# Output projection split in two: the delta-rule half of the first two feature blocks issued inside the MLA attention loop on banks 6 and 7, with a separate load semaphore for that half of the weight

A Trainium2 kernel in raw Bass, reviewed for correctness before it was run.

## The reference

~~~python
import math
import jax, jax.numpy as jnp
from jax import lax
import numpy as np
D_MODEL = 1024
BATCH = 1
SEQ = 256
DEPTH = 1
DEC_BATCH = 1
DEC_SEQ = 64
PAST_LEN = 256
CHUNK = 64
EPS = 1e-6
GDN_HEADS = 4
GDN_DK = 128
GDN_DV = 128
CONV_W = 4
GDN_QK = GDN_HEADS * GDN_DK
GDN_VW = GDN_HEADS * GDN_DV
CONV_DIM = 2 * GDN_QK + GDN_VW
MLA_HEADS = 4
Q_RANK = 384
KV_RANK = 256
NOPE_DIM = 128
ROPE_DIM = 64
V_DIM = 128
QK_DIM = NOPE_DIM + ROPE_DIM
ROPE_THETA = 10000.0
Q_BLOCK = 128
MIX_WIDTH = GDN_VW + MLA_HEADS * V_DIM
IN_WIDTH = CONV_DIM + GDN_VW + 2 * GDN_HEADS + Q_RANK + KV_RANK + ROPE_DIM
N_MEM = 256
MEM_HEADS = 4
MEM_HEAD_DIM = 128
N_EXPERTS = 32
TOP_K = 4
D_FF = D_MODEL
SWIGLU_ALPHA = 1.702
SWIGLU_LIMIT = 7.0
MOE_BLOCK = 128
kernel_name = 'hybrid_gdn_mla_memxattn_moe_stream_step'
F32 = jnp.float32
def rms_norm(x, gain):
    xf = x.astype(F32)
    y = xf * lax.rsqrt(jnp.mean(xf * xf, axis=-1, keepdims=True) + EPS)
    return (y * gain.astype(F32)).astype(x.dtype)
def l2_norm(x):
    xf = x.astype(F32)
    return xf * lax.rsqrt(jnp.sum(xf * xf, axis=-1, keepdims=True) + EPS)
def rope(x, pos):
    half = ROPE_DIM // 2
    inv = ROPE_THETA ** (-jnp.arange(half, dtype=F32) / half)
    ang = pos.astype(F32)[:, None] * inv[None, :]
    cos = jnp.cos(ang)[:, None, :]
    sin = jnp.sin(ang)[:, None, :]
    xf = x.astype(F32)
    x1, x2 = xf[..., :half], xf[..., half:]
    return jnp.concatenate([x1 * cos - x2 * sin, x2 * cos + x1 * sin], axis=-1).astype(x.dtype)
def causal_conv(u, past, w):
    S = u.shape[1]
    upad = jnp.concatenate([past.astype(u.dtype), u], axis=1)
    out = upad[:, 0:S] * w[0]
    for j in range(1, CONV_W):
        out = out + upad[:, j:j + S] * w[j]
    return jax.nn.silu(out), upad[:, upad.shape[1] - (CONV_W - 1):]
def gated_delta_rule(q, k, v, g, beta, s0, chunk):
    B, S, H, DK = q.shape
    DV = v.shape[-1]
    N = S // chunk
    q = l2_norm(q) * (DK ** -0.5)
    k = l2_norm(k)
    v = v.astype(F32)
    def blocks(t):
        return t.reshape(B, N, chunk, H, t.shape[-1]).transpose(1, 0, 3, 2, 4)
    qc, kc, vc = blocks(q), blocks(k), blocks(v)
    gc = g.astype(F32).reshape(B, N, chunk, H).transpose(1, 0, 3, 2)
    bc = beta.astype(F32).reshape(B, N, chunk, H).transpose(1, 0, 3, 2)
    gcum = jnp.cumsum(gc, axis=-1)
    tril = jnp.tril(jnp.ones((chunk, chunk), bool))
    strict = jnp.tril(jnp.ones((chunk, chunk), bool), -1)
    diff = gcum[..., :, None] - gcum[..., None, :]
    decay = jnp.where(tril, jnp.exp(jnp.where(tril, diff, 0.0)), 0.0)
    kb = kc * bc[..., None]
    vb = vc * bc[..., None]
    m = jnp.where(strict, jnp.einsum('nbhid,nbhjd->nbhij', kb, kc) * decay, 0.0)
    eye = jnp.eye(chunk, dtype=F32)
    tinv = lax.linalg.triangular_solve(eye + m, jnp.broadcast_to(eye, m.shape), left_side=True, lower=True)
    u = tinv @ vb
    w = tinv @ (kb * jnp.exp(gcum)[..., None])
    qk = jnp.where(tril, jnp.einsum('nbhid,nbhjd->nbhij', qc, kc) * decay, 0.0)
    def step(state, xs):
        q_i, k_i, u_i, w_i, qk_i, g_i = xs
        v_new = u_i - w_i @ state
        out = (q_i * jnp.exp(g_i)[..., None]) @ state + qk_i @ v_new
        g_last = g_i[..., -1]
        k_dec = k_i * jnp.exp(g_last[..., None] - g_i)[..., None]
        state = state * jnp.exp(g_last)[..., None, None] + jnp.einsum('bhld,bhle->bhde', k_dec, v_new)
        return state, out
    s_final, outs = lax.scan(step, s0.astype(F32), (qc, kc, u, w, qk, gcum))
    o = outs.transpose(1, 0, 3, 2, 4).reshape(B, S, H, DV)
    return o, s_final
def block_causal_attention(q, k, v, q_pos, k_pos):
    B, Sq, H, _ = q.shape
    qb = min(Q_BLOCK, Sq)
    nb = Sq // qb
    qs = q.reshape(B, nb, qb, H, q.shape[-1]).transpose(1, 0, 2, 3, 4)
    ps = q_pos.reshape(nb, qb)
    k_chunk = k_pos // CHUNK
    def one(args):
        qi, pi = args
        s = jnp.einsum('bqhd,bkhd->bhqk', qi, k).astype(F32)
        mask = k_chunk[None, :] <= (pi // CHUNK)[:, None]
        s = jnp.where(mask[None, None], s, -jnp.inf)
        pr = jax.nn.softmax(s, axis=-1).astype(v.dtype)
        return jnp.einsum('bhqk,bkhd->bqhd', pr, v)
    out = lax.map(one, (qs, ps))
    return out.transpose(1, 0, 2, 3, 4).reshape(B, Sq, H, v.shape[-1])
def memory_kv(mem, mem_norm, w_mk, w_mv, mk_norm):
    B = mem.shape[0]
    m = rms_norm(mem, mem_norm)
    k = rms_norm((m @ w_mk).reshape(B, N_MEM, MEM_HEADS, MEM_HEAD_DIM), mk_norm)
    v = (m @ w_mv).reshape(B, N_MEM, MEM_HEADS, MEM_HEAD_DIM)
    return k, v
def moe_ffn(h, w_router, b_router, w_gu, b_gu, w_down, b_down):
    T, D = h.shape
    logits = (h @ w_router + b_router).astype(F32)
    top_val, top_idx = lax.top_k(logits, TOP_K)
    gate = jax.nn.softmax(top_val, axis=-1)
    n_assign = T * TOP_K
    flat_e = top_idx.reshape(-1).astype(jnp.int32)
    flat_tok = jnp.arange(n_assign, dtype=jnp.int32) // TOP_K
    order = jnp.argsort(flat_e)
    e_sorted = flat_e[order]
    tok_sorted = flat_tok[order]
    gate_sorted = gate.reshape(-1)[order]
    counts = jnp.zeros((N_EXPERTS,), jnp.int32).at[flat_e].add(1)
    padded = (counts + MOE_BLOCK - 1) // MOE_BLOCK * MOE_BLOCK
    pad_end = jnp.cumsum(padded)
    pad_start = pad_end - padded
    start = jnp.cumsum(counts) - counts
    dest = pad_start[e_sorted] + jnp.arange(n_assign, dtype=jnp.int32) - start[e_sorted]
    n_blocks = -(-n_assign // MOE_BLOCK) + N_EXPERTS
    row_tok = jnp.full((n_blocks * MOE_BLOCK,), T, jnp.int32).at[dest].set(tok_sorted)
    h_pad = jnp.concatenate([h, jnp.zeros((1, D), h.dtype)], axis=0)
    rows = h_pad[row_tok].reshape(n_blocks, MOE_BLOCK, D)
    block_e = jnp.minimum(jnp.searchsorted(pad_end, jnp.arange(n_blocks, dtype=jnp.int32) * MOE_BLOCK, side='right'), N_EXPERTS - 1)
    def expert_block(args):
        xb, e = args
        gu = xb @ w_gu[e] + b_gu[e]
        gt = jnp.minimum(gu[:, :D_FF], SWIGLU_LIMIT)
        up = jnp.clip(gu[:, D_FF:], -SWIGLU_LIMIT, SWIGLU_LIMIT)
        act = gt * jax.nn.sigmoid(SWIGLU_ALPHA * gt) * (up + 1.0)
        return act @ w_down[e] + b_down[e]
    y_rows = lax.map(expert_block, (rows, block_e)).reshape(n_blocks * MOE_BLOCK, D)
    y = y_rows[dest] * gate_sorted[:, None].astype(h.dtype)
    return jax.ops.segment_sum(y, tok_sorted, num_segments=T)
def trunk_layer(x, lat_past, kpe_past, s0, conv_past, mem_k, mem_v, p):
    B, S, D = x.shape
    P = lat_past.shape[1]
    q_pos = P + jnp.arange(S, dtype=jnp.int32)
    k_pos = jnp.arange(P + S, dtype=jnp.int32)
    h = rms_norm(x, p['norm_mix'])
    proj = h @ p['w_in']
    idx = [int(i) for i in np.cumsum([CONV_DIM, GDN_VW, GDN_HEADS, GDN_HEADS, Q_RANK, KV_RANK])]
    u, z, a, b, cq, ckv, kpe = jnp.split(proj, idx, axis=-1)
    uc, conv_new = causal_conv(u, conv_past, p['conv_w'])
    qg = uc[..., :GDN_QK].reshape(B, S, GDN_HEADS, GDN_DK)
    kg = uc[..., GDN_QK:2 * GDN_QK].reshape(B, S, GDN_HEADS, GDN_DK)
    vg = uc[..., 2 * GDN_QK:].reshape(B, S, GDN_HEADS, GDN_DV)
    beta = jax.nn.sigmoid(b.astype(F32))
    g = -jnp.exp(p['a_log'].astype(F32)) * jax.nn.softplus(a.astype(F32) + p['dt_bias'].astype(F32))
    o_gdn, s_new = gated_delta_rule(qg, kg, vg, g, beta, s0, min(CHUNK, S))
    o_gdn = rms_norm(o_gdn.astype(x.dtype), p['gdn_norm']) * jax.nn.silu(z.reshape(B, S, GDN_HEADS, GDN_DV))
    c_q = rms_norm(cq, p['q_a_norm'])
    q = rms_norm((c_q @ p['w_qb']).reshape(B, S, MLA_HEADS, QK_DIM), p['q_norm'])
    q = jnp.concatenate([q[..., :NOPE_DIM], rope(q[..., NOPE_DIM:], q_pos)], axis=-1)
    lat_new = rms_norm(ckv, p['kv_a_norm'])
    kpe_new = rope(rms_norm(kpe, p['k_rope_norm'])[:, :, None, :], q_pos)[:, :, 0, :]
    lat_all = jnp.concatenate([lat_past.astype(x.dtype), lat_new], axis=1)
    kpe_all = jnp.concatenate([kpe_past.astype(x.dtype), kpe_new], axis=1)
    Sk = P + S
    kv = (lat_all @ p['w_kvb']).reshape(Sk and B, Sk, MLA_HEADS, NOPE_DIM + V_DIM)
    k_nope = rms_norm(kv[..., :NOPE_DIM], p['k_nope_norm'])
    v_mla = kv[..., NOPE_DIM:]
    k_mla = jnp.concatenate([k_nope, jnp.broadcast_to(kpe_all[:, :, None, :], (B, Sk, MLA_HEADS, ROPE_DIM))], axis=-1)
    o_mla = block_causal_attention(q * (QK_DIM ** -0.5), k_mla, v_mla, q_pos, k_pos)
    mix = jnp.concatenate([o_gdn.reshape(B, S, GDN_VW), o_mla.reshape(B, S, MLA_HEADS * V_DIM)], axis=-1)
    x = x + mix @ p['w_out']
    h = rms_norm(x, p['norm_mem'])
    qm = rms_norm((h @ p['w_mq']).reshape(B, S, MEM_HEADS, MEM_HEAD_DIM), p['mq_norm']) * (MEM_HEAD_DIM ** -0.5)
    sm = jnp.einsum('bqhd,bkhd->bhqk', qm, mem_k.astype(x.dtype)).astype(F32)
    pm = jax.nn.softmax(sm, axis=-1).astype(x.dtype)
    om = jnp.einsum('bhqk,bkhd->bqhd', pm, mem_v.astype(x.dtype))
    x = x + om.reshape(B, S, MEM_HEADS * MEM_HEAD_DIM) @ p['w_mo']
    h = rms_norm(x, p['norm_ffn'])
    y = moe_ffn(h.reshape(B * S, D), p['w_router'], p['b_router'], p['w_gu'], p['b_gu'], p['w_down'], p['b_down'])
    x = x + y.reshape(B, S, D)
    return x, lat_new, kpe_new, s_new.astype(s0.dtype), conv_new
def setup_inputs(seed: int = 0) -> dict:
    key = jax.random.key(seed)
    ks = iter(jax.random.split(key, 48))
    def nrm(shape, scale):
        return jax.random.normal(next(ks), shape, F32) * scale
    def gain(n):
        return 1.0 + nrm((DEPTH, n), 0.02)
    L = DEPTH
    dt = jnp.exp(jax.random.uniform(next(ks), (L, GDN_HEADS), F32, math.log(1e-3), math.log(1e-1)))
    dt_bias = dt + jnp.log(-jnp.expm1(-dt))
    a_log = jnp.log(jax.random.uniform(next(ks), (L, GDN_HEADS), F32, 1.0, 16.0))
    return {
        'x_prompt': nrm((BATCH, SEQ, D_MODEL), 1.0),
        'x_sample': nrm((DEC_BATCH, DEC_SEQ, D_MODEL), 1.0),
        'cache_kv_latent': nrm((L, DEC_BATCH, PAST_LEN, KV_RANK), 1.0),
        'cache_k_rope': nrm((L, DEC_BATCH, PAST_LEN, ROPE_DIM), 1.0),
        'state_gdn': nrm((L, DEC_BATCH, GDN_HEADS, GDN_DK, GDN_DV), 0.1),
        'state_conv': nrm((L, DEC_BATCH, CONV_W - 1, CONV_DIM), 1.0),
        'cache_mem_k': nrm((L, DEC_BATCH, N_MEM, MEM_HEADS, MEM_HEAD_DIM), 1.0),
        'cache_mem_v': nrm((L, DEC_BATCH, N_MEM, MEM_HEADS, MEM_HEAD_DIM), 1.0),
        'mem_prompt': nrm((BATCH, N_MEM, D_MODEL), 1.0),
        'norm_mix': gain(D_MODEL),
        'w_in': nrm((L, D_MODEL, IN_WIDTH), D_MODEL ** -0.5),
        'conv_w': nrm((L, CONV_W, CONV_DIM), CONV_W ** -0.5),
        'a_log': a_log,
        'dt_bias': dt_bias,
        'gdn_norm': gain(GDN_DV),
        'q_a_norm': gain(Q_RANK),
        'w_qb': nrm((L, Q_RANK, MLA_HEADS * QK_DIM), Q_RANK ** -0.5),
        'kv_a_norm': gain(KV_RANK),
        'w_kvb': nrm((L, KV_RANK, MLA_HEADS * (NOPE_DIM + V_DIM)), KV_RANK ** -0.5),
        'q_norm': gain(QK_DIM),
        'k_nope_norm': gain(NOPE_DIM),
        'k_rope_norm': gain(ROPE_DIM),
        'w_out': nrm((L, MIX_WIDTH, D_MODEL), MIX_WIDTH ** -0.5),
        'norm_mem': gain(D_MODEL),
        'mem_norm': gain(D_MODEL),
        'w_mq': nrm((L, D_MODEL, MEM_HEADS * MEM_HEAD_DIM), D_MODEL ** -0.5),
        'w_mk': nrm((L, D_MODEL, MEM_HEADS * MEM_HEAD_DIM), D_MODEL ** -0.5),
        'w_mv': nrm((L, D_MODEL, MEM_HEADS * MEM_HEAD_DIM), D_MODEL ** -0.5),
        'mq_norm': gain(MEM_HEAD_DIM),
        'mk_norm': gain(MEM_HEAD_DIM),
        'w_mo': nrm((L, MEM_HEADS * MEM_HEAD_DIM, D_MODEL), (MEM_HEADS * MEM_HEAD_DIM) ** -0.5),
        'norm_ffn': gain(D_MODEL),
        'w_router': nrm((L, D_MODEL, N_EXPERTS), D_MODEL ** -0.5),
        'b_router': nrm((L, N_EXPERTS), 0.01),
        'w_gu': nrm((L, N_EXPERTS, D_MODEL, 2 * D_FF), D_MODEL ** -0.5),
        'b_gu': nrm((L, N_EXPERTS, 2 * D_FF), 0.01),
        'w_down': nrm((L, N_EXPERTS, D_FF, D_MODEL), D_FF ** -0.5),
        'b_down': nrm((L, N_EXPERTS, D_MODEL), 0.01),
    }
def reference(x_prompt, x_sample, cache_kv_latent, cache_k_rope, state_gdn, state_conv, cache_mem_k, cache_mem_v,
              mem_prompt, norm_mix, w_in, conv_w, a_log, dt_bias, gdn_norm, q_a_norm, w_qb, kv_a_norm, w_kvb,
              q_norm, k_nope_norm, k_rope_norm, w_out, norm_mem, mem_norm, w_mq, w_mk, w_mv, mq_norm, mk_norm,
              w_mo, norm_ffn, w_router, b_router, w_gu, b_gu, w_down, b_down):
    yp, ys = x_prompt, x_sample
    bp = x_prompt.shape[0]
    dt = x_prompt.dtype
    p_lat, p_kpe, p_s, p_conv, p_mk, p_mv = [], [], [], [], [], []
    s_lat, s_kpe, s_s, s_conv = [], [], [], []
    for l in range(DEPTH):
        p = {
            'norm_mix': norm_mix[l], 'w_in': w_in[l], 'conv_w': conv_w[l], 'a_log': a_log[l],
            'dt_bias': dt_bias[l], 'gdn_norm': gdn_norm[l], 'q_a_norm': q_a_norm[l], 'w_qb': w_qb[l],
            'kv_a_norm': kv_a_norm[l], 'w_kvb': w_kvb[l], 'q_norm': q_norm[l], 'k_nope_norm': k_nope_norm[l],
            'k_rope_norm': k_rope_norm[l], 'w_out': w_out[l], 'norm_mem': norm_mem[l], 'w_mq': w_mq[l],
            'mq_norm': mq_norm[l], 'w_mo': w_mo[l], 'norm_ffn': norm_ffn[l], 'w_router': w_router[l],
            'b_router': b_router[l], 'w_gu': w_gu[l], 'b_gu': b_gu[l], 'w_down': w_down[l], 'b_down': b_down[l],
        }
        mk, mv = memory_kv(mem_prompt, mem_norm[l], w_mk[l], w_mv[l], mk_norm[l])
        yp, lat, kpe, s_fin, cv = trunk_layer(
            yp, jnp.zeros((bp, 0, KV_RANK), dt), jnp.zeros((bp, 0, ROPE_DIM), dt),
            jnp.zeros((bp, GDN_HEADS, GDN_DK, GDN_DV), dt), jnp.zeros((bp, CONV_W - 1, CONV_DIM), dt), mk, mv, p)
        p_lat.append(lat); p_kpe.append(kpe); p_s.append(s_fin); p_conv.append(cv); p_mk.append(mk); p_mv.append(mv)
        ys, lat2, kpe2, s_fin2, cv2 = trunk_layer(
            ys, cache_kv_latent[l], cache_k_rope[l], state_gdn[l], state_conv[l], cache_mem_k[l], cache_mem_v[l], p)
        s_lat.append(lat2); s_kpe.append(kpe2); s_s.append(s_fin2); s_conv.append(cv2)
    return (yp, ys, jnp.stack(p_lat), jnp.stack(p_kpe), jnp.stack(p_s), jnp.stack(p_conv), jnp.stack(p_mk),
            jnp.stack(p_mv), jnp.stack(s_lat), jnp.stack(s_kpe), jnp.stack(s_s), jnp.stack(s_conv))
_drawn_inputs = setup_inputs
def setup_inputs(seed=0):
    import zlib
    import numpy as np
    out = dict(_drawn_inputs(seed))
    spreads = {}
    factors = {'q_a_norm': 8.0,
     'kv_a_norm': 3.003,
     'q_norm': 5.65,
     'k_nope_norm': 5.731,
     'k_rope_norm': 3.582,
     'norm_mem': 4.374,
     'mem_norm': 2.823,
     'mq_norm': 4.954,
     'mk_norm': 2.893,
     'b_gu': 8.0,
     'b_down': 22.473,
     'gdn_norm': 2.82,
     'norm_ffn': 3.298,
     'b_router': 5.263}
    for name, (base, spread) in spreads.items():
        noise = np.random.default_rng([zlib.crc32(name.encode()), seed]).standard_normal(out[name].shape)
        drawn = base * np.exp(spread * noise) if base else spread * noise
        out[name] = __import__('jax').numpy.asarray(drawn.astype(out[name].dtype))
    for name, factor in factors.items():
        out[name] = (out[name] * factor).astype(out[name].dtype)
    return out
~~~

## The kernel before

This version passed the check below.

Parts that the change does not touch are left out, as marked.

~~~python
from contextlib import ExitStack
import numpy as np
import concourse.bass as bass
from concourse import mybir
F32 = mybir.dt.float32
BF16 = mybir.dt.bfloat16
I32 = mybir.dt.int32
ALU = mybir.AluOpType
ACT = mybir.ActivationFunctionType
AX = mybir.AxisListType.X
P = 128
D = 1024
KD = D // P
SEQ, DEC, PAST = 256, 64, 256
T = SEQ + DEC
TB = (T + P - 1) // P
CH = 64
NC = T // CH
CONV_DIM, CW = 1536, 4
NU, NZ = CONV_DIM // P, 4
H, HD = 4, 128
Q_RANK, KV_RANK, ROPE = 384, 256, 64
QK = HD + ROPE
IN_W = 2760
AB0 = (NU + NZ) * P
CL0 = AB0 + 2 * H
CLW = Q_RANK + KV_RANK + ROPE
NKEY = SEQ + PAST + DEC
NMEM = 256
E, TOPK, FF = 32, 4, 1024
SLOTS = 64
EPS = 1e-6
ALPHA, LIMIT = 1.702, 7.0
NEG = -1e30
BIG = 3e38
XTRA = T // SLOTS - 1
LIST = 32
LEVELS = (1, 2, 4, 8, 16, 32)
C_ID, C_ONE, C_MH, C_EP, C_US, C_U, C_LV, C_IO, C_COS, C_SIN, C_AM, C_E3, C_TH, C_EV, C_I2 = (
    0, 128, 256, 257, 260, 388, 452, 836, 1156, 1252, 1348, 1476, 1508, 1512, 1520)
C_HEAD, C_N = 260, 1584
# ... lines 42 to 70 left out
def trunk_kernel(nc, x_prompt, x_sample, cache_kv_latent, cache_k_rope, state_gdn, state_conv, cache_mem_k,
# ... lines 72 to 76 left out
    with ctx:
        def sb(name, cols, dt=F32, parts=P):
            return ctx.enter_context(nc.sbuf_tensor(name, [parts, cols], dt))
        sems = {}
        def sem(name):
            if name not in sems:
                sems[name] = ctx.enter_context(nc.semaphore(name))
            return sems[name]
        ONCE = {
# ... lines 86 to 97 left out
        NORM = {"x": 0, "mem": KD}
        ATT = {"mla": 0, "mem": H * TB}
        W = sb("weights", 24576)
        VK = sb("stream", 12288)
        V, KV = VK[:, 0:8192], VK[:, 8192:12288]
        KT = KV[:, 2816:4096]
        RH = sb("small_weights", 6912)
        R, HM = RH[:, 0:4352], RH[:, 4352:6912]
        W2 = sb("more_weights", 4 * FF)
        X = sb("x", TB * D)
        XS = sb("scaled", TB * D)
        CO = sb("const", C_N)
        GN = sb("gain_rows", 768)
        GC = sb("gain_cols", 64)
        SM = sb("stats", 480)
        PS = [ctx.enter_context(nc.psum_tensor(f"bank{i}", [P, 512], F32)) for i in range(8)]
# ... lines 114 to 141 left out
        UW = SEQ + DEC + 2 * (CW - 1)
        CU = SEQ + DEC + CW - 1
# ... lines 144 to 168 left out
        GROUPS = [(0, 4), (4, 8), (8, 10)]
# ... lines 170 to 174 left out
        MT, KQ = units(3840, W), units(4480, W)
# ... lines 176 to 214 left out
        wmo_sb = W[:, 4096:8192].rearrange("p (k n) -> p k n", k=4)
        xT = XS[:, 0:KD * T].rearrange("p (k t) -> p k t", k=KD)
        xraw = W2[:, 0:KD * T].rearrange("p (k t) -> p k t", k=KD)
        rstd_rows = W2[:, KD * T:KD * T + T]
        rstd_diag = W2[:, KD * T + T:KD * T + T + TB * P].rearrange("p (b i) -> p b i", b=TB)
# ... lines 220 to 226 left out
        GT, TILES, SLOTN, TURN = 4, 6, 9, 3
# ... lines 228 to 256 left out
        S = KT[:, 716:908].bitcast(BF16).rearrange("p (b a s) -> p b a s", b=TB, a=2)
# ... lines 258 to 276 left out
        RING = [("u", f) for f in (4, 5, 6, 7, 0, 1, 2, 3)] + [("ab", 0)] + [("u", f) for f in range(8, 12)] + \
            [("z", h) for h in range(NZ)] + [("cl", 0), ("cl", 1)] + [("vt", g) for g in range(3)] + \
            [("cl", 2), ("cl", 3), ("clp", 0)]
        CONVS = [f for kind, f in RING if kind == "u"]
        def ring_at(kind, i):
            return RING.index((kind, i))
        PB, QB = (2, 3, 7), (4, 5, 6)
        mla_units, mem_units = [], []
        for b in range(TB):
            for h in range(H):
                rows = P if b < 2 else DEC
                qs = slice(b * P, b * P + rows)
                ks = slice(0, (b + 1) * P) if b < 2 else slice(SEQ, NKEY)
                vs = [vk[:, i, h * P:(h + 1) * P] for i in range(b + 1)] if b < 2 else \
                    [vk[:, 2, h * P:(h + 1) * P], vk[:, 3, h * P:(h + 1) * P], vk[0:DEC, 4, h * P:(h + 1) * P]]
                mla_units.append((rows, [(qTn[:, h, qs], kT[:, h, ks]), (qTr[:, h, qs], kpeT[:, ks])],
                                  ks.stop - ks.start, b < 2, vs, hT[:, H + h, qs]))
        for b in range(TB):
            for h in range(H):
                rows = P if b < 2 else DEC
                qs = slice(b * P, b * P + rows)
                km, vm = (km_p, vm_p) if b < 2 else (km_s, vm_s)
                mem_units.append((rows, [(qmT[:, h, qs], km[:, h, :])], NMEM, False,
                                  [vm[:, i, h * P:(h + 1) * P] for i in range(2)], om[:, h, qs]))
        CS_AT, WQ_AT = 2, 7
        KVB = [(4, 6), (5, 7), (0, 1), (4, 7), (5, 6)]
        KTB = (2, 2, 2, 3, 5)
        X2_AT, MO_AT, X3T_AT = 0, {8: (0, 0), 9: (0, 1), 12: (1, 0), 13: (1, 1)}, 11
        CHAIN = [("pj", 0), ("pj", 1), ("cv", 0), ("pj", 2), ("si", 0), ("cv", 1), ("pj", 3), ("si", 1), ("cv", 2),
                 ("pj", 4), ("ms", 0), ("si", 2), ("cv", 3), ("pj", 5), ("si", 3), ("tables", 0), ("sq", 0), ("sq", 1), ("cv", 4),
                 ("pj", 6), ("ss", 0), ("rs", 0), ("sq", 2), ("ss", 1), ("rs", 1), ("sq", 3), ("nm", 0), ("cv", 5),
                 ("pj", 7), ("ss", 2), ("rs", 2), ("ss", 3), ("rs", 3), ("nm", 1), ("si", 4), ("cv", 6), ("nm", 2),
                 ("pj", 8), ("si", 5), ("cv", 7), ("nm", 3),
                 ("pj", 9), ("si", 6), ("si", 7), ("tables", 1), ("ab_in", 0), ("sq", 4), ("sq", 5), ("ab_g", 0),
                 ("pj", 10), ("ss", 4), ("rs", 4), ("sq", 6), ("ss", 5), ("rs", 5), ("sq", 7), ("gcum", 0), ("nm", 4),
                 ("nm", 5), ("gbc", 0),
                 ("pj", 11), ("ss", 6), ("rs", 6), ("ss", 7), ("rs", 7), ("dec", 0), ("nm", 6), ("nm", 7), ("dec_b", 0),
                 ("pj", 12), ("kq", 0), ("kq", 1), ("kq", 2), ("kt", 0), ("kt", 1), ("kt", 2), ("cm", 1),
                 ("pj", 13), ("t0", 0), ("t0", 1), ("t0", 2), ("cv", 8), ("si", 8),
                 ("p", 1, 0), ("p", 1, 1), ("p", 1, 2), ("cm", 2), ("pja", 14),
                 ("q", 1, 0), ("q", 1, 1), ("q", 1, 2), ("pjb", 14), ("cv", 9), ("si", 9),
                 ("p", 2, 0), ("p", 2, 1), ("p", 2, 2), ("cm", 3), ("pja", 15),
                 ("q", 2, 0), ("q", 2, 1), ("q", 2, 2), ("pjb", 15), ("cv", 10), ("si", 10),
                 ("p", 3, 0), ("p", 3, 1), ("p", 3, 2), ("cm", 4), ("pja", 16),
                 ("q", 3, 0), ("q", 3, 1), ("q", 3, 2), ("pjb", 16), ("cv", 11), ("si", 11),
                 ("p", 4, 0), ("p", 4, 1), ("p", 4, 2), ("cm", 5), ("pja", 17),
                 ("q", 4, 0), ("q", 4, 1), ("q", 4, 2), ("pjb", 17), ("kneg", 0),
                 ("p", 5, 0), ("p", 5, 1), ("p", 5, 2), ("pja", 18),
                 ("q", 5, 0), ("q", 5, 1), ("q", 5, 2), ("pjb", 18), ("qg", 0), ("kd", 0),
# ... lines 326 to 333 left out
        INSIDE = CHAIN[-5:]
        taken_at = [({"b": "out", "q": "q_norm", "k": "k_norm"}[m[0]], m[1]) for m in CHAIN if len(m) == 2 and m[0] in ("b", "q", "k")]
        used_at = [m for m in CHAIN if m[0] in ("out", "q_norm", "k_norm")]
        HEAD_NORMS = [used_at.index(m) for m in taken_at]
        def sums_so_far(step):
            squared = [m for m in CHAIN[:CHAIN.index(step) + 1]
                       if (len(m) == 2 and m[0] in ("b", "q", "k")) or (m[0] in ("pj", "pjb", "pjm") and RING[m[1]][0] in ("cl", "clp"))]
            return len(squared)
        block = ctx.enter_context(nc.Block())
        @block.sync
        def _(sp):
            def load(dst, src, name):
                sp.dma_start(dst, src).then_inc(sem(name), 16)
            def k_major(w, k0, k1):
                return w[k0 * P:k1 * P, :].rearrange("(k p) n -> p k n", p=P)
            def b_major(a):
# ... lines 350 to 356 left out
            def first_tiles(t0, t1):
                for t in range(t0, t1):
                    load(slot_sb[t], tile_rows(t // TILES, t % TILES, True), f"ld_slot{t}")
            for b in range(2):
                load(x3[:, b, :], x_prompt[0][b * P:(b + 1) * P, :], f"ld_x{b}")
            load(x3[0:DEC, 2, :], x_sample[0], "ld_x2")
            for n in range(2):
                load(wqk_sb[:, 4 * n:4 * n + 4, 512:1024], k_major(w_in[0][:, 512:1024], 4 * n, 4 * n + 4), f"ld_win0{'ab'[n]}")
            load(CO[:, C_HEAD:C_N], consts[:, C_HEAD:C_N], "ld_const")
            load(wqk_sb[:, :, 0:512], k_major(w_in[0][:, 0:512], 0, KD), "ld_win1")
            load(mem3, b_major(mem_prompt[0]), "ld_mem")
            load(wab_sb, k_major(w_in[0][:, AB0:AB0 + 2 * H], 0, KD), "ld_win1")
            load(wv_sb, k_major(w_in[0][:, 1024:CONV_DIM], 0, KD), "ld_win2")
            for src, c0, n in ((kv_a_norm, 0, 256), (q_norm, 256, 192), (k_rope_norm, 448, 64), (mk_norm, 512, 128),
                               (b_router, 640, 32), (dt_bias, 672, 4), (a_log, 676, 4)):
                load(GN[:, c0:c0 + n], src.broadcast_to([P, n]), "ld_gn")
            load(wz_sb, k_major(w_in[0][:, CONV_DIM:AB0], 0, KD), "ld_win3")
            load(wcl_sb, k_major(w_in[0][:, CL0:IN_W], 0, KD), "ld_win3")
            load(wqb_sb, k_major(w_qb[0], 0, 3), "ld_wq")
            load(wkvb_sb, k_major(w_kvb[0], 0, 2), "ld_wq")
            load(c_ffn2.rearrange("p (m i) -> p m i", i=2), norm_ffn[0].rearrange("(m p i) -> p m i", p=P, i=2), "ld_wr")
            sp.wait_ge(*at("conv_tr"))
            load(kcache, b_major(cache_mem_k[0, 0].rearrange("t h d -> t (h d)")), "ld_state")
            sp.wait_ge(sem("rows_tr"), KD)
            sp.wait_ge(*at("x1_sq"))
            sp.wait_ge(*at("x2_sq"))
            load(gstate[:, 1, :].rearrange("p (h v) -> p h v", h=H), state_gdn[0, 0].rearrange("h k v -> k h v"),
                 "ld_state")
            load(lat_past, b_major(cache_kv_latent[0, 0]), "ld_state")
            load(kpe_past, b_major(cache_k_rope[0, 0]), "ld_state")
            sp.wait_ge(sem("pj_ev"), ring_at("u", 11) + 1)
            load(wmk_sb, k_major(w_mk[0], 0, KD), "ld_wmk")
            sp.wait_ge(sem("pj_ev"), ring_at("z", NZ - 1) + 1)
            load(wmv_sb, k_major(w_mv[0], 0, KD), "ld_wmv")
            sp.wait_ge(*at("lat_ready"))
            sp.dma_start(b_major(p_lat[0, 0]), cl[:, 0:2, 384:640]).then_inc(sem("st_lat"), 16)
            sp.dma_start(s_lat[0, 0], cl[0:DEC, 2, 384:640]).then_inc(sem("st_lat"), 16)
            sp.wait_ge(*at("kpe_ready"))
            sp.dma_start(b_major(p_kpe[0, 0]), cl[:, 0:2, 640:704]).then_inc(sem("st_lat"), 16)
            sp.dma_start(s_kpe[0, 0], cl[0:DEC, 2, 640:704]).then_inc(sem("st_lat"), 16)
            sp.wait_ge(sem("km_tr"), 2)
            load(vm_s, b_major(cache_mem_v[0, 0].rearrange("t h d -> t (h d)")), "ld_vcache")
            sp.wait_ge(sem("state_new"), 4)
            sp.dma_start(p_s[0, 0].rearrange("h k v -> k h v"), gstate[:, 0, :].rearrange("p (h v) -> p h v", h=H))\
              .then_inc(sem("st_state"), 16)
            sp.wait_ge(sem("state_new"), 5)
            sp.dma_start(s_s[0, 0].rearrange("h k v -> k h v"), gstate[:, 1, :].rearrange("p (h v) -> p h v", h=H))\
              .then_inc(sem("st_state"), 16)
            sp.wait_ge(sem("gdn_mix"), NC)
            sp.wait_ge(sem("st_lat"), 64)
            sp.wait_ge(sem("cl_tr"), 7)
            for n in range(2):
                load(wout_sb[:, 4 * n:4 * n + 4, :], k_major(w_out[0], 4 * n, 4 * n + 4), "ld_wout")
            sp.wait_ge(sem("mk_ev"), 4)
            sp.dma_start(b_major(p_mv[0, 0].rearrange("t h d -> t (h d)")), vm_p).then_inc(sem("st_mk"), 16)
            sp.wait_ge(sem("mk_ready"), 2)
            sp.dma_start(b_major(p_mk[0, 0].rearrange("t h d -> t (h d)")), mk_out).then_inc(sem("st_mk"), 16)
            sp.wait_ge(sem("st_state"), 32)
            sp.wait_ge(sem("qT_ev"), TB)
            sp.wait_ge(sem("kT_ev"), 3)
            load(wmq_sb, k_major(w_mq[0], 0, KD), "ld_wout")
            sp.wait_ge(sem("kT_ev"), 5)
            load(wmo_sb, k_major(w_mo[0], 0, 4), "ld_wmo")
            sp.wait_ge(sem("cs_ev"), 6)
            sp.dma_start(p_conv[0, 0], cs_out[:, 0, :]).then_inc(sem("st_conv"), 16)
            sp.dma_start(s_conv[0, 0], cs_out[:, 1, :]).then_inc(sem("st_conv"), 16)
            for n in range(3):
                load(braw[32 * n:32 * n + 32, :], b_gu[0], "ld_bias")
            sp.wait_ge(sem("st_conv"), 32)
            sp.wait_ge(sem("st_mk"), 32)
            first_tiles(2, GT)
            sp.wait_ge(sem("att_o"), ATT["mem"])
            first_tiles(GT, TILES)
            sp.wait_ge(sem("x2_mm"), KD)
            load(wr_sb, k_major(w_router[0], 0, KD), "ld_wr")
            for n in range(3):
                load(bdn[32 * n:32 * n + 32, :], b_down[0], "ld_wr")
            sp.wait_ge(sem("x2_add"), KD)
            first_tiles(SLOTN - 1, SLOTN)
            sp.wait_ge(*at("qm_mm"))
# ... lines 437 to 442 left out
            def refill(n, i):
                sp.wait_ge(sem("tile_used"), i * (TURN * TILES) + (n - SLOTN + 1))
                dst, name, _ = tile_at(n)
                sp.dma_start(dst, tile_rows(bass.ds(i * TURN + n // TILES, 1), n % TILES, False)).then_inc(sem(name), 16)
            with sp.Fori(0, (E - 2) // TURN) as i:
                for n in range(SLOTN, SLOTN + TURN * TILES):
# ... lines 449 to 465 left out
            with sp.If(n_extra > 0):
                with sp.Fori(0, n_extra) as j:
                    e = sp.value_load(xlist[0:1, bass.ds(j, 1)], min_val=0, max_val=E - 1)
                    sp.wait_ge(sem("tile_used"), j * TILES + E * TILES)
                    for t in range(TILES):
                        sp.dma_start(slot_sb[t], tile_rows(bass.ds(e, 1), t, False)).then_inc(sem(f"ld_slot{t}"), 16)
                sp.wait_ge(*at("y_final"))
                for b in range(TB):
# ... lines 474 to 478 left out
        def _(pool):
# ... lines 480 to 499 left out
            for b in range(TB):
                pool.wait_ge(sem("x3_sq"), b + 1)
                v = ssq[:, 8 + b:9 + b]
                pool.tensor_scalar(v, v, 1.0 / D, EPS, ALU.mult, ALU.add).then_inc(sem("x3_rstd"), 1)
                pool.wait_ge(sem("x3_rstd"), 2 * b + 1)
                pool.tensor_tensor(v, v, minus_half, ALU.pow).then_inc(sem("x3_rstd"), 1)
        @block.scalar
        def _(act):
# ... lines 508 to 531 left out
            for k in range(KD):
# ... lines 533 to 538 left out
                elif k == 6:
                    act.wait_ge(*at("conv_tr"))
                    run(convw, PS[6][:, 320:416].rearrange("p (f j) -> p f j", j=8)[:, :, 0:7]).then_inc(mark("conv_ready"), 1)
                run(xraw[:, k, :], PS[k][:, 0:T]).then_inc(sem("xraw_ev"), 1)
            def mem_squares():
                act.wait_ge(sem("ld_mem"), 16)
# ... lines 545 to 736 left out
            for step, *at_ in CHAIN[:-len(INSIDE)]:
# ... lines 738 to 767 left out
                elif step == "lat":
                    latents()
                elif step == "q" and len(at_) == 1:
                    q_project(i)
                elif step == "q_t":
# ... lines 773 to 799 left out
                        rows, terms, nkeys, masked, vs, out = units[n - 2]
                        u = n % 2
                        act.wait_ge(sem("att_tr"), ATT[tag] + n - 1)
                        if n >= 4:
                            act.wait_ge(sem("att_pv"), ATT[tag] + n - 3)
                        if vs[-1].shape[0] == P:
                            m = run(probT[:, u, 0:len(vs) * P].rearrange("p (t q) -> p t q", q=P)[:, :, 0:rows],
                                    PS[2 + u][:, 0:len(vs) * P].rearrange("p (t q) -> p t q", q=P)[:, :, 0:rows])
                        else:
                            for t, v in enumerate(vs):
                                m = run(probT[0:v.shape[0], u, t * P:t * P + rows], PS[2 + u][0:v.shape[0], t * P:t * P + rows])
                        m.then_inc(sem("att_pt"), 1)
            def conv_states_and_keys(n):
                if n == 1:
                    kv_project(4)
                if n in (2, 3):
                    k_feature_major(n + 1)
                if CS_AT <= n < CS_AT + 6:
                    i = n - CS_AT
                    act.wait_ge(sem("cs_tr"), i + 1)
                    run(cs_out[:, i // 3, 512 * (i % 3):512 * (i % 3) + 512], PS[6 + i % 2][0:3, :]).then_inc(sem("cs_ev"), 1)
                if WQ_AT <= n < WQ_AT + KD:
                    k = n - WQ_AT
                    if k == 0:
                        act.wait_ge(sem("ld_wout"), 48)
                    run(wmq_sb[:, k, :], wmq_sb[:, k, :], scale=c_mem[:, k:k + 1]).then_inc(sem("wmq_ev"), 1)
            attention("mla", mla_units, QK ** -0.5, conv_states_and_keys)
            act.preload_act_table_set("natural_log_exp_and_others")
            for k in range(KD):
                act.wait_ge(sem("x2_add"), k + 1)
                if k >= 2:
                    act.wait_ge(sem("x2_sum"), k - 1)
                run(xsq[:, k % 2, :], xT[:, k, :], ACT.Square).then_inc(sem("x2_sq"), 1)
            act.wait_ge(*at("qm_mm"))
            act.wait_ge(sem("x2_mm"), KD)
            for h in range(H):
                run(qsq[:, h, :], PS[2 + h][:, 0:T], ACT.Square).then_inc(sem("qm_sq"), 1)
            for h in range(H + 1):
                if h < H:
                    act.wait_ge(sem("qm_step"), h + 1)
                    run(qvar[:, h, :], qvar[:, h, :], ACT.Ln).then_inc(sem("qm_sq"), 1)
                if h >= 1:
                    act.wait_ge(sem("qm_sq"), H + h)
                    run(qvar[:, h - 1, :], qvar[:, h - 1, :], ACT.Exp, scale=-0.5).then_inc(sem("qm_rstd"), 1)
            def square_rows(b):
                act.wait_ge(sem("x3_add"), 2 * b + 2)
                act.activation(xs3[:, b, :], x3[:, b, :], ACT.Square, accum_out=ssq[:, 8 + b:9 + b]).then_inc(sem("x3_sq"), 1)
            def rows_feature_major(b):
                rows = P if b < 2 else DEC
                for half in range(2):
                    act.wait_ge(sem("blk_tr"), 2 * TB + 2 * b + half + 1)
                    run(hT[:, 4 * half:4 * half + 4, b * P:b * P + rows],
                        PS[6 + half][:, :].rearrange("p (k t) -> p k t", k=4)[:, :, 0:rows]).then_inc(sem("x3_ev"), 1)
            def part(b, i):
# ... lines 854 to 898 left out
        def _(pe):
# ... lines 900 to 1236 left out
            for step, *at_ in CHAIN[:-len(INSIDE)]:
# ... lines 1238 to 1260 left out
                elif step == "p":
                    level_product(*at_)
                elif step == "q" and len(at_) == 2:
                    level_update(*at_)
                elif step == "w":
# ... lines 1266 to 1290 left out
            def attention(tag, units, between, behind=None):
                for n in range(len(units) + 3):
                    between(n)
                    if n < len(units):
                        rows, terms, nkeys, masked, vs, out = units[n]
                        if tag == "mem" and n < H:
                            pe.wait_ge(sem("qm_step"), H + n + 1)
                        if n >= 2:
# ... lines 1299 to 1322 left out
                    if behind is not None:
                        behind(n)
            pe.wait_ge(sem("kT_ev"), 2)
            pe.wait_ge(sem("v_raw"), 3)
            def conv_states_and_keys(n):
                if n == 1:
                    kv_project(4)
                if n == 2:
                    pe.wait_ge(sem("km_ev"), 4)
                    k_feature_major(3)
                    pe.wait_ge(sem("v_raw"), 4)
                if n == 3:
                    pe.wait_ge(sem("kT_ev"), 4)
                    k_feature_major(4)
                    pe.wait_ge(sem("v_raw"), 5)
                if n == 4:
                    pe.wait_ge(sem("kT_ev"), 5)
                if CS_AT <= n < CS_AT + 6:
                    i = n - CS_AT
                    if i >= 2:
                        pe.wait_ge(sem("cs_ev"), i - 1)
                    for f in range(4):
                        m = tr(PS[6 + i % 2][0:3, f * P:(f + 1) * P], ulast[:, 4 * (i % 3) + f, i // 3, :])
                    m.then_inc(sem("cs_tr"), 1)
            attention("mla", mla_units, conv_states_and_keys)
            pe.wait_ge(sem("cs_ev"), 6)
            pe.wait_ge(sem("wmq_ev"), KD)
            for k in range(KD + 1):
                if k < KD:
                    if k >= 2:
                        pe.wait_ge(sem("x2_add"), k - 1)
                    for i in range(KD):
                        if k == 0 and i == 0:
                            pe.wait_ge(sem("ld_wout"), 48)
                        if k == 0 and i == 4:
                            pe.wait_ge(sem("att_o"), ATT["mem"])
                        m = mm(PS[k % 2][:, 0:T], wout_sb[:, i, k * P:(k + 1) * P], hT[:, i, :], i == 0, i == KD - 1)
                    m.then_inc(sem("x2_mm"), 1)
                if k >= 1:
                    j = k - 1
                    pe.wait_ge(sem("x2_add"), j + 1)
                    for h in range(H):
                        m = mm(PS[2 + h][:, 0:T], wmq_sb[:, j, h * P:(h + 1) * P], xT[:, j, :], j == 0, j == KD - 1)
                    if j == KD - 1:
                        m.then_inc(mark("qm_mm"), 1)
                    if j == KD - 1:
                        pe.wait_ge(sem("x2_sum"), KD - 1)
                        mm(PS[6][:, 0:T], ones, xsum).then_inc(sem("x2_ss"), 1)
            pe.wait_ge(sem("x2_add"), KD)
            for h in range(H):
                pe.wait_ge(sem("qm_sq"), h + 1)
                if h == 3:
                    pe.wait_ge(*at("eps_ready"))
                mm(PS[(0, 1, 7, 6)[h]][:, 0:T], ones, qsq[:, h, :]).then_inc(sem("x2_ss"), 1)
            def mem_out(b, half):
                rows = P if b < 2 else DEC
                pe.wait_ge(sem("att_o"), ATT["mem"] + 4 * b + 4)
                if b == 0:
                    pe.wait_ge(sem("x2_ev"), 5 + half)
                else:
                    pe.wait_ge(sem("x3_ev"), 2 * b - 1 + half)
                if b == 0 and half == 0:
                    pe.wait_ge(sem("ld_wmo"), 16)
                for h in range(H):
# ... lines 1387 to 1403 left out
            def x_and_mem_out(n):
                if X2_AT <= n < X2_AT + 2 * TB:
# ... lines 1406 to 1412 left out
                    for k in range(4):
                        m = tr(PS[6 + half][0:rows, k * P:(k + 1) * P], xT[:, 4 * half + k, b * P:b * P + rows])
                    m.then_inc(sem("blk_tr"), 1)
                if n in MO_AT and n < X3T_AT:
                    mem_out(*MO_AT[n])
                if n == X3T_AT:
                    rows_feature_major(0)
            def mem_out_behind(n):
                if n in MO_AT and n > X3T_AT:
                    mem_out(*MO_AT[n])
            pe.wait_ge(sem("ld_vcache"), 16)
# ... lines 1424 to 1426 left out
            def router(b):
                rows = P if b < 2 else DEC
                pe.wait_ge(sem("x3_ev"), 2 * b + 2)
                for k in range(KD):
                    m = mm(PS[b][0:rows, 0:E], hT[:, k, b * P:b * P + rows], wr_sb[:, k, :], k == 0, k == KD - 1)
                m.then_inc(sem("lg_mm"), 1)
            pe.wait_ge(sem("att_ex"), ATT["mem"] + H * TB)
# ... lines 1434 to 1467 left out
            def gather(n, passes=((0, 1, 2),)):
                pe.wait_ge(sem("slots_ready"), n + 1)
                for blocks in passes:
                    if len(passes) > 1:
                        pe.wait_ge(sem("parts_ready"), blocks[-1] + 1)
                    for k in range(KD):
                        for b in blocks:
                            for s in range(3):
                                first = b == 0 and s == 0 and (k == 0 or len(passes) == 1)
                                last = b == TB - 1 and s == 2 and (k == KD - 1 or len(passes) == 1)
                                m = mm(PS[4][:, k * SLOTS:(k + 1) * SLOTS], xparts[:, b, s, k * P:(k + 1) * P],
                                       S[:, b, 0, :], first, last)
# ... lines 1480 to 1483 left out
            def down_bias():
                for half in range(2):
                    m = mm(PS[3][64 * half:64 * half + 64, :], sel, bd3[:, 512 * half:512 * half + 512], True, False)
                m.then_inc(sem("bias_mm"), 1)
            def gate_up(it, tiles, before=None, between=None):
                pe.wait_ge(sem("sel_ready"), it + 1)
                for g in range(2):
                    for half in range(2):
                        c = g * FF + half * 512
                        m = mm(PS[g][64 * half:64 * half + 64, :], sel, b3[:, c:c + 512], True, False)
                def part(k, g):
                    for half in range(2):
# ... lines 1496 to 1582 left out
        def _(dve):
# ... lines 1584 to 1637 left out
            link(tt(x_junk[2][0:DEC, :], x3[0:DEC, 2, :], x3[0:DEC, 2, :], ALU.mult))
            dve.tensor_reduce(ssq[0:DEC, 2:3], x_junk[2][0:DEC, :], AX, ALU.add).then_inc(mark("x2_sq"), 1)
            dve.wait_ge(sem("ld_head"), 16)
            dve.wait_ge(*at("x_rstd"))
# ... lines 1642 to 1805 left out
            def scan_b(c):
# ... lines 1807 to 1812 left out
                for h in range(H):
                    g = gstate[:, s, h * P:(h + 1) * P]
                    u, half_ = h // 2, h % 2
                    m = dve.scalar_tensor_tensor(g, g, eglast[:, half_, 2 * c + u:2 * c + u + 1], PS[5 + half_][:, u * P:(u + 1) * P],
                                                 ALU.mult, ALU.add)
                m.then_inc(sem("state_new"), 1)
            def scan_out(c):
                dve.wait_ge(sem("o_copy"), c + 1)
                scale_heads(otok, P, HD).then_inc(sem("o_norm"), 1)
            def scan_mix(c):
                dve.wait_ge(sem("o_tr"), c + 1)
                dve.scalar_tensor_tensor(hT[:, 0:H, c * CH:(c + 1) * CH],
                                         PS[3][:, 256:512].rearrange("p (h t) -> p h t", h=H), c_gdn,
                                         ztile[:, :, c * CH:(c + 1) * CH], ALU.mult, ALU.mult)\
# ... lines 1827 to 1840 left out
            for step, *at_ in CHAIN[:-len(INSIDE)]:
# ... lines 1842 to 1858 left out
                elif step == "cm":
                    level_mask(i)
                elif step == "q" and len(at_) == 2:
                    level_update(*at_)
                elif step == "kneg":
# ... lines 1864 to 1886 left out
            def attention(tag, units, scale, after=None):
                for n in range(len(units) + 3):
                    if n < len(units):
# ... lines 1890 to 1894 left out
                        if masked:
                            link(tt(sc[:, nkeys - P:nkeys], sc[:, nkeys - P:nkeys], amask, ALU.add))
                        a = amx[0:rows, n % 2:n % 2 + 1]
                        link(dve.tensor_reduce(a, sc, AX, ALU.max))
                        ts(a, a, -scale).then_inc(sem("att_mx"), 1)
                    if 1 <= n <= len(units):
                        rows, terms, nkeys, masked, vs, out = units[n - 1]
                        u = (n - 1) % 2
                        dve.wait_ge(sem("att_ex"), ATT[tag] + n)
                        link(dve.reciprocal(arec[0:rows, u:u + 1], asum[0:rows, u:u + 1]))
                        p = prob[0:rows, u, 0:nkeys]
                        ts(p, p, arec[0:rows, u:u + 1]).then_inc(sem("att_nm"), 1)
                    if n >= 3:
                        rows, terms, nkeys, masked, vs, out = units[n - 3]
                        dve.wait_ge(sem("att_pv"), ATT[tag] + n - 2)
                        dve.tensor_copy(out, PS[4 + (n - 3) % 2][:, 0:rows]).then_inc(sem("att_o"), 1)
                    if after is not None:
                        after(n)
            def last_keys(n):
                if n < 2:
                    k_norm(3 + n)
            attention("mla", mla_units, QK ** -0.5, last_keys)
            def x2_add(k):
                dve.wait_ge(sem("x2_mm"), k + 1)
                tt(xT[:, k, :], xraw[:, k, :], PS[k % 2][:, 0:T], ALU.add).then_inc(sem("x2_add"), 1)
            def bias_step(i, raw, parts):
                j = i % 6
                if j:
                    dve.wait_ge(sem("b3_step"), i)
                elif i == 0:
                    dve.wait_ge(sem("ld_bias"), 48)
                if j == 0:
                    m = dve.tensor_copy(parts, raw)
                elif j == 1:
                    m = tt(raw, raw, parts, ALU.subtract)
                elif j == 2:
                    m = dve.tensor_copy(parts[32:64, :], raw[32:64, :])
                elif j == 3:
                    m = dve.tensor_copy(parts[64:96, :], raw[64:96, :])
                elif j == 4:
                    m = tt(raw[64:96, :], raw[64:96, :], parts[64:96, :], ALU.subtract)
                else:
                    m = dve.tensor_copy(parts[64:96, :], raw[64:96, :])
                m.then_inc(sem("b3_step"), 1)
            def x2_sum(k):
                dve.wait_ge(sem("x2_sq"), k + 1)
                if k >= 2:
                    dve.wait_ge(sem("x2_sum"), k - 1)
                tt(xsum, xsq[:, 0, :] if k == 1 else xsum, xsq[:, k % 2, :], ALU.add).then_inc(sem("x2_sum"), 1)
            dve.memset(x3[DEC:P, 2, :], 0.0)
            for k in range(KD):
                x2_add(k)
                if k >= 1:
                    x2_sum(k)
                if k >= 2:
                    bias_step(k - 2, braw, b3)
            dve.wait_ge(sem("x2_ss"), 1)
            ts(eps2, PS[6][:, 0:T], EPS / D, EPS * EPS, ALU.mult, ALU.add).then_inc(mark("eps_ready"), 1)
            dve.wait_ge(*at("eps_ready"))
            for h in range(H):
                dve.wait_ge(sem("x2_ss"), h + 2)
                dve.scalar_tensor_tensor(qvar[:, h, :], PS[(0, 1, 7, 6)[h]][:, 0:T], 1.0 / HD, eps2, ALU.mult, ALU.add)\
                    .then_inc(sem("qm_step"), 1)
            for h in range(H):
# ... lines 1959 to 1969 left out
            def x3_add(i):
# ... lines 1971 to 1975 left out
                r0 = 64 * half if b == 2 else 0
                tt(xx, xx, PS[(4 if b == 2 else 6) + half][r0:r0 + rows, :], ALU.add).then_inc(sem("x3_add"), 1)
            def x3_scale(b):
                dve.wait_ge(sem("x3_rstd"), 2 * b + 2)
# ... lines 1980 to 2000 left out
            def top_k(b):
# ... lines 2002 to 2004 left out
                link(dve.scalar_tensor_tensor(lg[0:rows, b, 0:E], PS[b][0:rows, 0:E], ssq[0:rows, 8 + b:9 + b],
                                              g_router[0:rows, :], ALU.mult, ALU.add))
                link(dve.max(top8[0:rows, b, :], lg[0:rows, b, 0:E]))
                dve.tensor_copy(rep8[0:rows, b, 0:TOPK], top8[0:rows, b, 0:TOPK])
# ... lines 2009 to 2038 left out
            link(dve.scalar_tensor_tensor(r, PS[3][:, 0:96].rearrange("p (b e) -> p b e", b=TB), 1.0, mask,
                                          ALU.add, ALU.mult))
            link(ts(r, r, 1.0, None, ALU.subtract))
            def gates():
                dve.wait_ge(sem("gate_exp"), TB)
                link(tt(gate, gate, mask, ALU.mult))
                for b in range(TB):
                    rows = P if b < 2 else DEC
                    link(dve.tensor_reduce(gsum[0:rows, b:b + 1], gate[0:rows, b, :], AX, ALU.add))
                    link(dve.reciprocal(gsum[0:rows, b:b + 1], gsum[0:rows, b:b + 1]))
                    link(ts(gate[0:rows, b, :], gate[0:rows, b, :], gsum[0:rows, b:b + 1]))
# ... lines 2050 to 2074 left out
            def activations(it):
# ... lines 2076 to 2081 left out
                dve.wait_ge(sem("act_ready"), it * 2 + 1)
                dve.scalar_tensor_tensor(act_sb, up_sb, 1.0, sig_sb, ALU.add, ALU.mult).then_inc(sem("act_ready"), 1)
            def accumulate(it, e, second=6):
                dve.tensor_copy(gcur, gate[:, :, bass.ds(e, 1)].rearrange("p b a -> p (b a)")).then_inc(sem("gcur_ready"), 1)
# ... lines 2086 to 2098 left out
            link(ts(flags, CO[0:E, C_TH:C_TH + XTRA], cnt, None, ALU.is_lt))
            dve.tensor_reduce(tot, flags, AX, ALU.add).then_inc(mark("tot_ready"), 1)
            last_part(2)
            gates()
# ... lines 2103 to 2142 left out
_INS = ['x_prompt', 'x_sample', 'cache_kv_latent', 'cache_k_rope', 'state_gdn', 'state_conv', 'cache_mem_k',
# ... lines 2144 to 2147 left out
_OUTS = [(1, SEQ, D), (1, DEC, D), (1, 1, SEQ, KV_RANK), (1, 1, SEQ, ROPE), (1, 1, H, HD, HD), (1, 1, 3, CONV_DIM),
         (1, 1, NMEM, H, HD), (1, 1, NMEM, H, HD), (1, 1, DEC, KV_RANK), (1, 1, DEC, ROPE), (1, 1, H, HD, HD),
         (1, 1, 3, CONV_DIM)]
def kernel(**inputs):
# ... lines 2152 to 2155 left out
    for name in _INS:
        a = np.ascontiguousarray(inputs[name])
        arrays[f"in_{name}"] = a
        args.append(nc.dram_tensor(f"in_{name}", a.shape, F32, kind="ExternalInput").ap())
    arrays["in_consts"] = constants()
    args.append(nc.dram_tensor("in_consts", (P, C_N), F32, kind="ExternalInput").ap())
    for i, shape in enumerate(_OUTS):
        args.append(nc.dram_tensor(f"out_{i}", shape, F32, kind="ExternalOutput").ap())
# ... lines 2164 to 2167 left out
~~~

## The change

The output projection sums eight weight tiles per block of 128 output features: four over the gated delta rule heads and four over the MLA heads. The delta-rule half is ready before MLA attention ends, so its products for feature blocks 0 and 1 are issued one per attention step, in banks 6 and 7, once the convolution-state transposes have left those banks. After attention the tensor engine adds only the MLA half for those two blocks. The first half of `w_out` gets its own semaphore, `ld_wgo`, so the early products need not wait for the rest.

~~~diff
--- before.py
+++ after.py
@@ -297,9 +297,9 @@
                 qs = slice(b * P, b * P + rows)
                 km, vm = (km_p, vm_p) if b < 2 else (km_s, vm_s)
                 mem_units.append((rows, [(qmT[:, h, qs], km[:, h, :])], NMEM, False,
                                   [vm[:, i, h * P:(h + 1) * P] for i in range(2)], om[:, h, qs]))
-        CS_AT, WQ_AT = 2, 7
+        CS_AT, WQ_AT, GO_AT = 2, 7, 8
         KVB = [(4, 6), (5, 7), (0, 1), (4, 7), (5, 6)]
         KTB = (2, 2, 2, 3, 5)
         X2_AT, MO_AT, X3T_AT = 0, {8: (0, 0), 9: (0, 1), 12: (1, 0), 13: (1, 1)}, 11
         CHAIN = [("pj", 0), ("pj", 1), ("cv", 0), ("pj", 2), ("si", 0), ("cv", 1), ("pj", 3), ("si", 1), ("cv", 2),
@@ -404,10 +404,10 @@
               .then_inc(sem("st_state"), 16)
             sp.wait_ge(sem("gdn_mix"), NC)
             sp.wait_ge(sem("st_lat"), 64)
             sp.wait_ge(sem("cl_tr"), 7)
-            for n in range(2):
-                load(wout_sb[:, 4 * n:4 * n + 4, :], k_major(w_out[0], 4 * n, 4 * n + 4), "ld_wout")
+            load(wout_sb[:, 0:4, :], k_major(w_out[0], 0, 4), "ld_wgo")
+            load(wout_sb[:, 4:8, :], k_major(w_out[0], 4, 8), "ld_wout")
             sp.wait_ge(sem("mk_ev"), 4)
             sp.dma_start(b_major(p_mv[0, 0].rearrange("t h d -> t (h d)")), vm_p).then_inc(sem("st_mk"), 16)
             sp.wait_ge(sem("mk_ready"), 2)
             sp.dma_start(b_major(p_mk[0, 0].rearrange("t h d -> t (h d)")), mk_out).then_inc(sem("st_mk"), 16)
@@ -820,9 +820,9 @@
                     run(cs_out[:, i // 3, 512 * (i % 3):512 * (i % 3) + 512], PS[6 + i % 2][0:3, :]).then_inc(sem("cs_ev"), 1)
                 if WQ_AT <= n < WQ_AT + KD:
                     k = n - WQ_AT
                     if k == 0:
-                        act.wait_ge(sem("ld_wout"), 48)
+                        act.wait_ge(sem("ld_wout"), 32)
                     run(wmq_sb[:, k, :], wmq_sb[:, k, :], scale=c_mem[:, k:k + 1]).then_inc(sem("wmq_ev"), 1)
             attention("mla", mla_units, QK ** -0.5, conv_states_and_keys)
             act.preload_act_table_set("natural_log_exp_and_others")
             for k in range(KD):
@@ -1343,21 +1343,28 @@
                         pe.wait_ge(sem("cs_ev"), i - 1)
                     for f in range(4):
                         m = tr(PS[6 + i % 2][0:3, f * P:(f + 1) * P], ulast[:, 4 * (i % 3) + f, i // 3, :])
                     m.then_inc(sem("cs_tr"), 1)
+                if GO_AT <= n < GO_AT + KD:
+                    k, i = (n - GO_AT) // 4, (n - GO_AT) % 4
+                    if i == 0:
+                        pe.wait_ge(sem("cs_ev"), 5 + k)
+                    if n == GO_AT:
+                        pe.wait_ge(sem("ld_wgo"), 16)
+                    mm(PS[6 + k][:, 0:T], wout_sb[:, i, k * P:(k + 1) * P], hT[:, i, :], i == 0, False)
+            def x2_bank(k):
+                return PS[6 + k] if k < 2 else PS[k % 2]
             attention("mla", mla_units, conv_states_and_keys)
-            pe.wait_ge(sem("cs_ev"), 6)
             pe.wait_ge(sem("wmq_ev"), KD)
             for k in range(KD + 1):
                 if k < KD:
                     if k >= 2:
                         pe.wait_ge(sem("x2_add"), k - 1)
-                    for i in range(KD):
-                        if k == 0 and i == 0:
-                            pe.wait_ge(sem("ld_wout"), 48)
+                    for i in range(4 if k < 2 else 0, KD):
                         if k == 0 and i == 4:
+                            pe.wait_ge(sem("ld_wout"), 32)
                             pe.wait_ge(sem("att_o"), ATT["mem"])
-                        m = mm(PS[k % 2][:, 0:T], wout_sb[:, i, k * P:(k + 1) * P], hT[:, i, :], i == 0, i == KD - 1)
+                        m = mm(x2_bank(k)[:, 0:T], wout_sb[:, i, k * P:(k + 1) * P], hT[:, i, :], i == 0, i == KD - 1)
                     m.then_inc(sem("x2_mm"), 1)
                 if k >= 1:
                     j = k - 1
                     pe.wait_ge(sem("x2_add"), j + 1)
@@ -1915,9 +1922,9 @@
                     k_norm(3 + n)
             attention("mla", mla_units, QK ** -0.5, last_keys)
             def x2_add(k):
                 dve.wait_ge(sem("x2_mm"), k + 1)
-                tt(xT[:, k, :], xraw[:, k, :], PS[k % 2][:, 0:T], ALU.add).then_inc(sem("x2_add"), 1)
+                tt(xT[:, k, :], xraw[:, k, :], (PS[6 + k] if k < 2 else PS[k % 2])[:, 0:T], ALU.add).then_inc(sem("x2_add"), 1)
             def bias_step(i, raw, parts):
                 j = i % 6
                 if j:
                     dve.wait_ge(sem("b3_step"), i)
~~~

## The check

The check is the build for the chip, then a run in the instruction-level simulator with its race detector on. The run must end, and the outputs must be finite and agree with the reference within bounds. The ways it can end:

A. it passes
B. a data race: two accesses to the same memory (SBUF, PSUM or DRAM) that nothing orders, a PSUM bank conflict among them
C. a semaphore race: a wait that different increments can meet, or an increment or clear that is not ordered with a wait and can change what the wait sees
D. deadlock or hang: instructions wait on each other for ever, whether the build finds the cycle, the simulator stops, or the run times out
E. NaN or inf turns up in an output or on the way
F. wrong values: finite, but they differ from the reference by more than the check allows
G. a read of memory that was never written or still holds another tile's data, or an access out of bounds
H. the build refuses the kernel: no space, an operand or instruction that the hardware rules do not allow, or a check of the builder such as low-precision accumulation
I. the chip stops the program with an error

## The review, before the run

**Trip count of the early products (least trusted place).** The new code sits in the tensor engine's `conv_states_and_keys(n)`. Only `attention` calls it, through `between(n)`, under `for n in range(len(units) + 3)`.
- `mla_units` has TB·H entries. TB = (320+127)//128 = 3 and H = 4, so there are 12 units and n runs from 0 to 14.
- The guard `GO_AT <= n < GO_AT + KD` with `GO_AT = 8` wants n = 8..15, which is eight trips.
- With `k, i = (n - GO_AT) // 4, (n - GO_AT) % 4`, n = 8..11 gives k=0, i=0..3. n = 12..14 gives k=1, i=0..2.
- The pair k=1, i=3 belongs to n = 15, which never comes.
- `WQ_AT = 7` with the same width ends exactly at 14, so the weight scaling fits and the new window runs one past the end.

The later loop does not recover the product. `for i in range(4 if k < 2 else 0, KD)` starts block 1 at i=4. Output features 128..255 therefore lose delta-rule head 3 for all 320 tokens.

**Size of the loss.** `gdn_norm` is about 2.82 and the rms of silu(z) is about 0.6, so each element of `hT[:, 3, :]` is near 1.7. Over 128 terms with weights of scale 1/32 the missing sum is about 1.7·√128/32 ≈ 0.6. The residual entering has unit scale. The error also feeds the memory query, the router and `yp`/`ys`, so it is far beyond rounding.

**Would something else fire first?**
- Bank 6: the last state transpose there is i=4. `pe.wait_ge(sem("cs_ev"), 5 + k)` with k=0 waits for its evacuation. Safe.
- Bank 7: the last is i=5, and at n=12 the wait is for 6. Safe. This also covers the removed `cs_ev` wait after the loop.
- Other users of banks 6 and 7: `KVB[3]` and `KVB[4]` name them, but the tensor engine has waited `v_raw` 5 and `kT_ev` 5 by n=4. Visible attention uses are `PS[2 + u]` and `PS[4 + ...]`.
- Accumulation: `i == 0` starts each group in its own bank. Per the Trainium skill's "PSUM — Partial Sum Buffer", a starting matmul clears accumulate bits only in its own bank and quadrants. Interleaved score and transpose matmuls in other banks leave the open groups alone. No uninitialised read arises: block 1's group starts at n=12 and is merely one term short.
- Reuse: `PS[6]` for the sum of squares follows `x2_add` ≥ 8. Bank 7 in `(0, 1, 7, 6)` follows `x2_add` KD, and the second use of bank 6 follows `eps_ready`. Safe.
- Banks 0 and 1 are first written at k=2 and 3, after `x2_add` ≥ 1 and 2. Those follow `att_o` for all MLA units, so the score readers are done.
- The vector engine reads `PS[6 + k] if k < 2 else PS[k % 2]`, matching `x2_bank`.

**Semaphores.**
- `ld_wgo` has one load and one wait for 16. `ld_wout` now has `w_out` rows 4..7 plus `w_mq`, 32 in all, and both visible waits say 32.
- `x2_mm` still rises once per k, eight in all.
- The early reads of `hT[:, 0:4, :]` are ordered by the sync engine's `gdn_mix` wait before the `ld_wgo` load. Attention writes `hT` only at `H + h`.

**Deadlock.** At n=8 the tensor engine needs the scalar engine's step 6, and at n=12 its step 7. Neither depends on a later tensor step. The waits in front of the `ld_wgo` load concern work before attention or its first steps. No cycle.

**Build.** Each product is 128 by 320 in fp32, inside one bank. One semaphore is added.

A: 3%, B: 2%, C: 1%, D: 2%, E: 0.5%, F: 90%, G: 0.5%, H: 0.5%, I: 0.5%

Forecast: F.

## The result

The version gave wrong values.

~~~text
output 0 (1, 256, 1024): relative error 3.748e-01 (under 2e-2 is asked for); farthest at (0, 78, 820): 18.723684310913086 for -6.320154190063477
output 1 (1, 64, 1024): relative error 2.937e-01 (under 2e-2 is asked for); farthest at (0, 61, 242): -7.033671855926514 for 6.317209243774414
output 2 (1, 1, 256, 256): relative error 3.496e-07 (under 2e-2 is asked for); farthest at (0, 0, 25, 5): 9.196372032165527 for 9.196377754211426
output 3 (1, 1, 256, 64): relative error 1.796e-06 (under 2e-2 is asked for); farthest at (0, 0, 251, 33): -0.757066011428833 for -0.7572264671325684
output 4 (1, 1, 4, 128, 128): relative error 6.999e-06 (under 2e-2 is asked for); farthest at (0, 0, 1, 53, 54): 0.7242081761360168 for 0.7242186665534973
output 5 (1, 1, 3, 1536): relative error 3.797e-07 (under 2e-2 is asked for); farthest at (0, 0, 0, 1435): -2.05021595954895 for -2.0502138137817383
output 6 (1, 1, 256, 4, 128): relative error 4.413e-07 (under 2e-2 is asked for); farthest at (0, 0, 120, 1, 119): -5.2208170890808105 for -5.220808029174805
output 7 (1, 1, 256, 4, 128): relative error 4.807e-07 (under 2e-2 is asked for); farthest at (0, 0, 115, 0, 51): 9.62929630279541 for 9.629308700561523
output 8 (1, 1, 64, 256): relative error 3.419e-07 (under 2e-2 is asked for); farthest at (0, 0, 56, 145): 8.801761627197266 for 8.801767349243164
output 9 (1, 1, 64, 64): relative error 3.083e-06 (under 2e-2 is asked for); farthest at (0, 0, 37, 33): 2.424121856689453 for 2.424299716949463
output 10 (1, 1, 4, 128, 128): relative error 6.555e-06 (under 2e-2 is asked for); farthest at (0, 0, 3, 80, 39): 0.7395060062408447 for 0.7395240068435669
output 11 (1, 1, 3, 1536): relative error 3.261e-07 (under 2e-2 is asked for); farthest at (0, 0, 2, 1309): -2.9658069610595703 for -2.9658052921295166
~~~

## The repair

A later version passed the same check. Against the failing version:

~~~diff
--- before.py
+++ after.py
@@ -1338,23 +1338,22 @@
                 if n == 4:
                     pe.wait_ge(sem("kT_ev"), 5)
                 if CS_AT <= n < CS_AT + 6:
                     i = n - CS_AT
                     if i >= 2:
                         pe.wait_ge(sem("cs_ev"), i - 1)
                     for f in range(4):
                         m = tr(PS[6 + i % 2][0:3, f * P:(f + 1) * P], ulast[:, 4 * (i % 3) + f, i // 3, :])
                     m.then_inc(sem("cs_tr"), 1)
-                if GO_AT <= n < GO_AT + KD:
-                    k, i = (n - GO_AT) // 4, (n - GO_AT) % 4
+                for g in {GO_AT: (0, 1)}.get(n, (n - GO_AT + 1,) if n > GO_AT else ()):
+                    k, i = g // 4, g % 4
                     if i == 0:
                         pe.wait_ge(sem("cs_ev"), 5 + k)
-                    if n == GO_AT:
                         pe.wait_ge(sem("ld_wgo"), 16)
                     mm(PS[6 + k][:, 0:T], wout_sb[:, i, k * P:(k + 1) * P], hT[:, i, :], i == 0, False)
             def x2_bank(k):
                 return PS[6 + k] if k < 2 else PS[k % 2]
             attention("mla", mla_units, conv_states_and_keys)
             pe.wait_ge(sem("wmq_ev"), KD)
             for k in range(KD + 1):
                 if k < KD:
                     if k >= 2:
~~~

## Why

**The fault.** The tensor engine calls `conv_states_and_keys(n)` once per trip of `for n in range(len(units) + 3)`. `mla_units` holds TB·H = 3·4 = 12 units, so n takes the values 0 to 14. The early products are guarded by `if GO_AT <= n < GO_AT + KD:` with `GO_AT = 8` and `KD = 8`, which asks for n = 8 to 15. Only seven of those eight trips exist.

**The product that is lost.** The line `k, i = (n - GO_AT) // 4, (n - GO_AT) % 4` gives block 0 its i = 0 to 3 at n = 8 to 11. Block 1 gets i = 0, 1 and 2 at n = 12, 13 and 14. The pair k = 1, i = 3 falls on n = 15 and is never issued.

The loop after attention does not pick it up. `for i in range(4 if k < 2 else 0, KD)` starts block 1 at i = 4. Bank 7 therefore closes with seven of its eight weight tiles added. Output features 128 to 255 lack delta-rule head 3 for all 320 tokens.

**Why only values go wrong.** The group in bank 7 starts properly at n = 12 and every byte read has been written. `x2_mm` is incremented after the later products and not by the early ones. No wait misses an increment, and the result is finite.

**How it reaches the message.** `x2_add` adds bank 7 to the residual as `xT[:, 1, :]`. That residual feeds the memory query, the router and the final outputs. Outputs 0 and 1 are wrong, with relative errors 3.748e-01 and 2.937e-01. Outputs 2 to 11 do not depend on the output projection, and they agree to 7e-06 or better.

The farthest point of output 0 is column 820, outside features 128 to 255, so the damage spread through later stages. The farthest point of output 1, column 242, is inside them.

**The repair.** The new loop `for g in {GO_AT: (0, 1)}.get(n, (n - GO_AT + 1,) if n > GO_AT else ()):` issues g = 0 and 1 at n = 8, then one product per trip, reaching g = 7 at n = 14. All eight products now fit in the trips that exist. With `k, i = g // 4, g % 4`, block 1 starts at n = 11, where its `cs_ev` wait for 6 still guards bank 7. This cures the fault: the missing product is issued, and the check passes. Apart from the loop header and the `k, i` line, the only printed change is the removed `if n == GO_AT:`.

Dropping `if n == GO_AT:` has nothing to do with the fault. The `ld_wgo` wait now sits under `i == 0` and runs twice for a value already reached the second time.

**Not settled.** The runs do not separate the direct loss from changed expert choices in the router. The report gives no intermediate values, so bank 7 itself was not seen.

## On a chip

The chip would also give wrong outputs, because the eighth early product is missing from the instruction stream itself and no timing or memory state could supply it. This rests on the code; no chip run is shown.

## The review in hindsight

The review was right in both cause and letter. The deciding step was to count the caller's trips before trusting the guard: twelve units plus three gives n up to 14, while the window needs n = 15. It then checked that the later loop starts block 1 at i = 4, which turned a missed trip into a lost term.

Its size estimate of about 0.6 per element concerned the direct loss only. It also named the memory query and router as paths for the error, which fits a farthest point in column 820.

One statement was incomplete. It said that `KVB[3]` and `KVB[4]` name banks 6 and 7, but `KVB[0] = (4, 6)` and `KVB[1] = (5, 7)` name them too. The lines that raise `v_raw` and `kT_ev` are not printed, but the repaired version uses the same banks from n = 8 and passes, so the conclusion stands.

## What to carry to other kernels

When work is spread over the trips of a loop owned by another routine, write down the first and last trip and check that the window of the new work ends inside them. A guard such as `start <= n < start + count` drops the tail silently when the loop is shorter. If a later loop skips the terms that were moved, add the two sets of indices and confirm that they cover every term once. A lost term that neither starts its accumulation group nor carries a semaphore increment can leave semaphores and written bytes in order, so that only the values show it.
